# A change to a kernel

A Trainium2 kernel in raw Bass. Each change is traced through the code before it is run; then its result is given, and at the end why.

## The inputs

From the reference program:

~~~python
D_MODEL = 1024
BATCH = 1
SEQ = 256
DEPTH = 2
D_FF = 2816
FFN_RES_SCALE = 0.5
RMS_EPS = 1e-6
PLE_DIM = 256
QBLK = 128
A_HEADS = 8
A_KV_HEADS = 2
A_GROUP = A_HEADS // A_KV_HEADS
A_HEAD_DIM = 64
WINDOW = 128
B_HEADS = 8
B_Q_LORA = 256
B_KV_LORA = 128
B_NOPE_DIM = 64
B_ROPE_DIM = 32
B_V_DIM = 64
ROPE_THETA = 10000.0
C_HEADS = 16
C_HEAD_DIM = 64
FORGET_BIAS_CENTER = 3.0
N_EVEN = (DEPTH + 1) // 2
N_ODD = DEPTH // 2
EVEN_IN_SPLITS = (A_HEADS * A_HEAD_DIM, A_KV_HEADS * A_HEAD_DIM, A_KV_HEADS * A_HEAD_DIM, B_Q_LORA, B_KV_LORA, B_ROPE_DIM)
EVEN_IN_DIM = A_HEADS * A_HEAD_DIM + 2 * A_KV_HEADS * A_HEAD_DIM + B_Q_LORA + B_KV_LORA + B_ROPE_DIM
EVEN_MIX_DIM = A_HEADS * A_HEAD_DIM + B_HEADS * B_V_DIM
ODD_MIX_DIM = C_HEADS * C_HEAD_DIM
ODD_IN_DIM = 3 * ODD_MIX_DIM + C_HEADS
DEPTH_2 = 1
N_MEM = 256
EPS = 1e-6
NEG = -1e30
MOBA_HEADS = 8
MOBA_HD = 64
MOBA_WIDTH = MOBA_HEADS * MOBA_HD
MOBA_BLOCK = 256
MOBA_TOPK = 3
Q_CHUNK = 128
GMLP_GROUPS = 8
def setup_inputs(seed=0):
    out = dict(first_inputs(seed))
    for name, value in second_inputs(seed + 1).items():
        if name != "x":
            out[name + "_2"] = value
    return out
def setup_inputs(seed=0):
    import zlib
    import numpy as np
    out = dict(_drawn_inputs(seed))
    spreads = {}
    factors = {'ple_norm': 2.811,
     'ev_sinks': 3.7,
     'ev_cq_norm': 4.412,
     'ev_ckv_norm': 3.123,
     'norm_mix_g_2': 4.866,
     'gmlp_norm_g_2': 8.0,
     'norm_xa_g_2': 8.0,
     'norm_mem_g_2': 8.0,
     'norm_ffn_g_2': 30.88,
     'final_g_2': 31.968}
    for name, (base, spread) in spreads.items():
        noise = np.random.default_rng([zlib.crc32(name.encode()), seed]).standard_normal(out[name].shape)
        drawn = base * np.exp(spread * noise) if base else spread * noise
        out[name] = __import__('jax').numpy.asarray(drawn.astype(out[name].dtype))
    for name, factor in factors.items():
        out[name] = (out[name] * factor).astype(out[name].dtype)
    return out
~~~

## The kernel

This version passes the check below. Parts that the changes do not touch are left out, as marked.

~~~python
from contextlib import ExitStack
import concourse.bass as bass
from concourse import mybir
import numpy as np
F32 = mybir.dt.float32
F32R = mybir.dt.float32r
U32 = mybir.dt.uint32
BF16 = mybir.dt.bfloat16
ACT = mybir.ActivationFunctionType
ALU = mybir.AluOpType
AX = mybir.AxisListType.X
P = 128
T, D = 256, 1024
NT, KC = T // P, D // P
BLK, UB = 512, 4
# ... lines 16 to 19 left out
HEADS_A, KV_A, DA = 8, 2, 64
HEADS_B, NOPE, ROPE_B, DVB = 8, 64, 32, 64
# ... lines 22 to 33 left out
LEAD = 2
WARM = 10
def units(k, n, width=BLK):
# ... lines 37 to 51 left out
N_UNITS = sum(n for _, n in stream_plan())
def columns(items):
    at, out = 0, {}
# ... lines 55 to 58 left out
GAINS, N_GAINS = columns(
    [(f"{n}{l}", KC) for l in range(DEPTH) for n in ("ffa", "mix", "ffb", "ple")]
    + [("cq", QLORA // P), ("ckv", 1), ("mix2", KC), ("xa", KC), ("mem", KC), ("ffn", KC), ("final", KC), ("bs", G_GRP)])
# ... lines 62 to 67 left out
        at, n = CONSTS[name]
# ... lines 69 to 105 left out
def build(nc, a, stop=None):
    with ExitStack() as ctx:
# ... lines 108 to 111 left out
        pe_done, act_done = Signal(sem("pe_done")), Signal(sem("act_done"))
        dve_done, pool_done = Signal(sem("dve_done")), Signal(sem("pool_done"))
# ... lines 114 to 116 left out
        chunk_loaded = [[sem(f"chunk_loaded{u}_{b}") for b in range(UB - 1)] + [unit_loaded[u]] for u in range(2)]
# ... lines 118 to 138 left out
        bank = [ctx.enter_context(nc.psum_tensor(f"bank{b}", [P, BLK], F32)) for b in range(8)]
# ... lines 140 to 153 left out
        def gain(name, k):
            return gains[:, GAINS[name][0] + k:GAINS[name][0] + k + 1]
        def rstd(t, col=0):
# ... lines 157 to 160 left out
            return h[:, t, k * P:(k + 1) * P]
        def trig(name, half, heads):
            tab = const(name).rearrange("p (t c f) -> p t c f", t=NT, c=2)
            return [tab[:, :, c, :].unsqueeze(2).broadcast_to([P, NT, heads, half]) for c in range(2)]
        def f32(ap):
            return ap.bitcast(F32)
        ident = const("ident")
        last_gained = gated[:, 2:4, :].rearrange("p a b -> p (a b)")
        junk = gated[:, :, :].rearrange("p a b -> p (a b)")
        n_soon = CONSTS["trig_b"][0]
        first, at = {}, 0
        for name, n in stream_plan():
            first[name] = at
            at += n
        stored = list(range(N_UNITS))
        for l in range(DEPTH):
# ... lines 177 to 186 stand in the diff
            elif u >= RING:
                sp.wait_ge(*dve_done["w_lo", u - RING])
            size = P * UB * BLK
            sp.dma_start(raw[:, u % RING, :, :].rearrange("p b n -> p (b n)"),
                         a["w"][stored[u] * size:(stored[u] + 1) * size].rearrange("(p n) -> p n", p=P)).then_inc(unit_loaded[u % RING], 16)
        def split_hi(act, u):
            if u < N_UNITS and u not in plain:
                act.wait_ge(unit_loaded[u % RING], 16 * (u // RING + 1))
                if u >= RING:
                    act.wait_ge(*pe_done["used", u - RING])
                act.activation(w_hi[:, u % RING, :, :], raw[:, u % RING, :, :], ACT.Copy).then_inc(*act_done.mark("w_hi", u))
        def split_lo(e, u):
            if u < N_UNITS and u not in plain:
                e.wait_ge(*act_done["w_hi", u])
                e.tensor_tensor(w_lo[:, u % RING, :, :], raw[:, u % RING, :, :], f32(w_hi[:, u % RING, :, :]),
                                ALU.subtract).then_inc(*dve_done.mark("w_lo", u))
        def load_by_chunks(sp, u, meanwhile=None):
            size = P * UB * BLK
            unit = a["w"][stored[u] * size:(stored[u] + 1) * size].rearrange("(p b n) -> p b n", p=P, b=UB)
            for b in range(UB):
                sp.dma_start(raw[:, u, b, :], unit[:, b, :]).then_inc(chunk_loaded[u][b], 16)
# ... lines 208 to 220 left out
        def take(pe, u):
            pe.wait_ge(*act_done["w_hi", u])
            pe.wait_ge(*dve_done["w_lo", u])
            return u % RING
        def product(pe, out, s, b, width, hi, lo, start, stop):
            pe.matmul(out, hi, w_hi[:, s, b, 0:width], start=start, stop=False)
            pe.matmul(out, hi, w_lo[:, s, b, 0:width], start=False, stop=False)
            return pe.matmul(out, lo, w_hi[:, s, b, 0:width], start=False, stop=stop)
        def transpose_to(pe, out, src):
            return pe.transpose(out, src, ident[0:src.shape[0], 0:src.shape[0]])
# ... lines 231 to 235 left out
        def tensor_lift(pe, key, src, k0, chunks, b):
            for k in range(k0, min(k0 + 2, chunks)):
                for t in range(NT):
                    at = (k - k0) * T + t * P
                    last = transpose_to(pe, bank[b][:, at:at + P], src(t, k))
            last.then_inc(*pe_done.mark("lift", key, k0))
        def scalar_lift(act, key, k0, chunks, b, gain_of, hi):
            act.wait_ge(*pe_done["lift", key, k0])
            for k in range(k0, min(k0 + 2, chunks)):
                act.activation(hi[:, k, :], bank[b][:, (k - k0) * T:(k - k0 + 1) * T], ACT.Copy,
                               scale=gain_of(k) if gain_of else 1.0).then_inc(*act_done.mark("lift_hi", key, k))
            act_done.also("lift_hi", key, k0)
        def vector_lift(dve, key, k0, chunks, b, gain_of, hi, lo):
            dve.wait_ge(*act_done["lift_hi", key, k0])
# ... lines 250 to 258 left out
        def wait_lift(pe, key, k):
            if k % 2 == 0:
                pe.wait_ge(*act_done["lift_hi", key, k])
                pe.wait_ge(*dve_done["lift_lo", key, k])
# ... lines 263 to 271 left out
        def scalar_first(act):
            for k in range(UB):
                act.wait_ge(*pe_done["lift", "ffa0", k])
                act.activation(x_hi[:, k, :], first_lift(k), ACT.Copy,
                               scale=gain("ffa0", k)).then_inc(*act_done.mark("lift_hi", "ffa0", k))
                split_hi_chunk(act, 0, k)
        def vector_first(dve):
            for k in range(UB):
                dve.wait_ge(*act_done["lift_hi", "ffa0", k])
                dve.scalar_tensor_tensor(x_lo[:, k, :], first_lift(k), gain("ffa0", k), f32(x_hi[:, k, :]), ALU.mult,
                                         ALU.subtract).then_inc(*dve_done.mark("lift_lo", "ffa0", k))
                split_lo_chunk(dve, 0, k)
        def scalar_first_rest(act):
            wait_h(act, None, 1)
            scalar_squares(act, "ffa0", h_tile, D, 0)
            for k in (4, 6):
                scalar_lift(act, "ffa0", k, KC, k // 2, lambda k: gain("ffa0", k), x_hi)
# ... lines 289 to 291 left out
            act.wait_ge(*pool_done["rstd", "ffa0"])
        def vector_first_rest(dve):
            vector_mean(dve, "ffa0", D, 0)
            for k in (4, 6):
                vector_lift(dve, "ffa0", k, KC, k // 2, lambda k: gain("ffa0", k), x_hi, x_lo)
# ... lines 297 to 299 left out
            dve.wait_ge(*pool_done["rstd", "ffa0"])
        def wait_first(pe, k):
            if k < UB or k % 2 == 0:
                pe.wait_ge(*act_done["lift_hi", "ffa0", k])
# ... lines 304 to 316 left out
        def pool_root(pool, key, col):
            pool.wait_ge(*dve_done["mean", key])
            pool.tensor_tensor(small[:, col + 4:col + 6], small[:, col + 2:col + 4], const("power"),
                               ALU.pow).then_inc(*pool_done.mark("rstd", key))
        def tensor_normed(pe, key, prev, part, banks=(6, 7, 2, 3)):
            wait_h(pe, prev, part)
            for i in (0, 1):
                tensor_lift(pe, key, h_chunk, 4 * part + 2 * i, KC, banks[2 * part + i])
        def scalar_normed(act, key, part, name, prev, banks=(6, 7, 2, 3)):
            for i in (0, 1):
                scalar_lift(act, key, 4 * part + 2 * i, KC, banks[2 * part + i], lambda k: gain(name, k), x_hi)
            if part:
                wait_h(act, prev, 1)
                scalar_squares(act, key, h_tile, D, 0)
                act.wait_ge(*pool_done["rstd", key])
        def vector_normed(dve, key, part, name, banks=(6, 7, 2, 3)):
            for i in (0, 1):
                vector_lift(dve, key, 4 * part + 2 * i, KC, banks[2 * part + i], lambda k: gain(name, k), x_hi, x_lo)
            if part:
                vector_mean(dve, key, D, 0)
                dve.wait_ge(*pool_done["rstd", key])
        def x_at(first=0):
            return (lambda k: x_hi[:, first + k, :]), (lambda k: x_lo[:, first + k, :])
        def a_at(first=0):
# ... lines 341 to 344 left out
        def tensor_plain_unit(pe, u, operand, ks, pair, width, base, name):
            pe.wait_ge(unit_loaded[u % RING], 16 * (u // RING + 1))
            for t in range(NT):
                for k in ks:
                    last = pe.matmul(bank[pair[t]][:, 0:width], operand(k)[:, t * P:(t + 1) * P],
                                     raw[:, u % RING, base + k - ks[0], 0:width], start=k == ks[0], stop=k == ks[-1])
                last.then_inc(*pe_done.mark("block", *name, t))
            pe_done.also("used", u)
        def tensor_unit(pe, u, operand, chunks, ks, pair, width, base=0, ready=None, between=None, name=None):
            hi, lo = operand
            s = u % RING
            for t in range(NT):
                if t == 1 and between:
                    between()
                for k in ks:
                    if ready and t == 0:
                        ready(k)
                    last = product(pe, bank[pair[t]][:, 0:width], s, base + k - ks[0], width, hi(k)[:, t * P:(t + 1) * P],
                                   lo(k)[:, t * P:(t + 1) * P], k == 0, k == chunks - 1)
                last.then_inc(*pe_done.mark("unit", u, t))
                if name:
                    pe_done.also("block", *name, t)
            pe_done.also("used", u)
        def tensor_to_h(pe, stage, u0, operand, chunks, ready, hand, begun=False):
            for n in range(2):
                pair = ((6, 7) if begun else (4, 5), (0, 1))[n]
                for i, k0 in enumerate(range(0, chunks, UB)):
# ... lines 372 to 377 left out
                    tensor_unit(pe, u, operand, chunks, range(k0, k0 + UB), pair, BLK, ready=ready if n == 0 else None,
                                between=hand if n and chunks == UB else None,
# ... lines 380 to 390 left out
        def tensor_begin(pe, u, att, i):
# ... lines 392 to 397 left out
            if k == UB - 1:
                last.then_inc(*pe_done.mark("unit", u, t))
# ... lines 400 to 407 left out
        def vector_to_h(dve, stage, n, begun=False):
            pair = ((6, 7) if begun else (4, 5), (0, 1))[n]
            for t in range(NT):
                dve.wait_ge(*pe_done["block", stage, n, t])
                cols = h[:, t, n * BLK:(n + 1) * BLK]
                dve.tensor_tensor(cols, bank[pair[t]][:, :], cols, ALU.add).then_inc(*dve_done.mark("h", stage, n, t))
# ... lines 414 to 418 left out
        def tensor_up(pe, key, c, u, between=None, ready=None, meanwhile=None, free=None):
            for i in range(2):
                s = u + i if u + i < 2 else take(pe, u + i)
                for t in range(NT):
# ... lines 423 to 432 left out
                    last.then_inc(*pe_done.mark("unit", u + i, t))
# ... lines 434 to 459 left out
        def tensor_ffn(pe, n, prev, hand):
            def ready(k):
                (wait_first(pe, k) if n == "ffa0" else wait_lift(pe, n, k))
            tensor_up(pe, n, 0, ffn_up(n, 0), lambda: tensor_normed(pe, n, prev, 1), ready)
            for c in range(1, NFC):
                def free(t, c=c):
# ... lines 466 to 482 left out
        def scalar_ffn(act, n, prev, hand):
            def silu(c):
                for t in range(NT):
                    act.wait_ge(*pe_done["up", n, c, t])
                    act.activation(gated[:, 2 * (c % 2) + t, :], bank[gu(c)[t]][:, 0:FC], ACT.Silu,
                                   scale=rstd(t)).then_inc(*act_done.mark("silu", n, c, t))
# ... lines 489 to 555 left out
        def tensor_ple(pe, l, prev, hand):
# ... lines 557 to 564 left out
            for n in range(2):
                for i in range(2):
# ... lines 567 to 570 left out
                    tensor_unit(pe, u, x_at(), KC, range(4 * i, 4 * i + 4), GATE_BANKS[n], BLK,
                                ready=(lambda k: wait_lift(pe, key, k)) if n == 0 else None, name=(key, n) if i else None)
# ... lines 573 to 577 left out
        def scalar_ple(act, l, prev, hand):
            key, g0, p0 = f"ple{l}", first[f"ple_gate{l}"], first[f"ple_proj{l}"]
            def gate(n):
                for t in range(NT):
                    act.wait_ge(*pe_done["block", key, n, t])
                    act.activation(ple_gate[:, t, n * BLK:(n + 1) * BLK], bank[GATE_BANKS[n][t]][:, :], ACT.Sigmoid,
                                   scale=rstd(t)).then_inc(*act_done.mark("ple_gate", l, n, t))
# ... lines 585 to 624 left out
        def tensor_turn(pe, key, src, rows, i, m, b, free=()):
            for signal, name in free:
                pe.wait_ge(*signal[name])
            for j in range(i, i + m):
                for t in range(NT):
                    at = (j - i) * T + t * P
                    last = transpose_to(pe, bank[b][0:rows, at:at + P], src(t, j))
            last.then_inc(*pe_done.mark("turn", key, i))
        def turned_out(e, by, key, i, places, b, scale):
            e.wait_ge(*pe_done["turn", key, i])
            for r0, r1, c0, c1, place in places:
                if by == 0:
                    last = e.activation(place, bank[b][r0:r1, c0:c1], ACT.Copy, scale=scale)
                else:
                    last = e.tensor_scalar(place, bank[b][r0:r1, c0:c1], scale, None, ALU.mult)
            last.then_inc(*(act_done, dve_done)[by].mark("turned", key, i))
        def whole(dst, i, m, rows=P):
            return [(0, rows, 0, m * T, dst[0:rows, i:i + m, :].rearrange("p a b -> p (a b)"))]
# ... lines 643 to 648 left out
        def scale_out(e, t, psum, place, col=0):
            if t == 0:
                return e.activation(place, psum, ACT.Copy, scale=rstd(t, col))
            return e.tensor_scalar(place, psum, rstd(t, col), None, ALU.mult)
        def values_out(e, t, psum, padded, heads, col=0):
# ... lines 654 to 659 left out
        class Attention:
# ... lines 661 to 671 left out
            def soft(self, s):
                nk = len(self.keys(self.steps[s][0])) * P
                src = self.sc[:, s % 2, 0:2 * nk] if self.bias else bank[s % 2][:, 0:2 * nk]
# ... lines 675 to 682 left out
            def tensor_step(self, pe, s):
# ... lines 684 to 705 left out
                if self.at(s - 3):
# ... lines 707 to 711 left out
                    elif self.prev:
                        pe.wait_ge(*dve_done["o_lo", self.prev, 6 + r])
                    pe.wait_ge(*act_done["weights", key, r])
                    for j in range(2):
                        for i, tile in enumerate(tiles):
# ... lines 717 to 792 left out
        def rotate(dve, key, x1, x2, cos, sin, t1, t2):
# ... lines 794 to 802 left out
            dve.tensor_tensor(x2, x2, t1, ALU.add).then_inc(*dve_done.mark("rotated", key))
        def up_to(n):
            return list(range(n + 1))
        N_IN, WB = 1184, NOPE + ROPE_B
        pin, v_a = view(0, NT, N_IN), view(2400, NT, KV_A, 2, P)
        qt_a, kt_a = view(3424, HEADS_A, T), view(5472, 1, T)
        qb, kcat, v_b = view(5728, NT, HEADS_B, WB), view(7264, NT, HEADS_B, WB), view(8800, NT, HEADS_B, P)
        qt_b, kt_b = view(10848, HEADS_B, T), view(12896, HEADS_B, T)
        ex_e, tmp = view(14944, 3, BLK), view(16480, 576)
        sinks = small[:, 64:64 + HEADS_A]
        alibi = one_i.rearrange("p (h k) -> p h k", h=HEADS_A)
        flat_qb = qb.rearrange("p t h d -> p t (h d)")
        att_a = Attention("A", HEADS_A, up_to, lambda hd, n: qt_a[:, hd, n * P:(n + 1) * P], lambda hd: kt_a[:, 0, :],
                          lambda hd, t: v_a[:, t, hd // 4, hd % 2, :], a_at(), shaped(one_j, 2, BLK), ex_e,
                          lambda n, h0: alibi[:, h0:h0 + 2, (P if n == 0 else 0):T], sinks)
        att_b = Attention("B", HEADS_B, up_to, lambda hd, n: qt_b[0:WB, hd, n * P:(n + 1) * P], lambda hd: kt_b[0:WB, hd, :],
                          lambda hd, t: v_b[:, t, hd, :], x_at(4), None, ex_e, prev="A", diagonal=True, base=8)
# ... lines 820 to 826 stand in the diff
            return pin[:, t, 1024:1152]
        def turn_latent(j):
            i = 2 * (j % 4)
# ... lines 830 to 890 stand in the diff
                        pe.wait_ge(*act_done["turned", "kb", 4])
                        pe.wait_ge(*dve_done["turned", "kb", 6])
                    tensor_begin(pe, o0, "A", s - BEGIN)
            for c in range(UB):
                tensor_begun_rest(pe, "mix0", o0 + 1, "B", 1, c)
            tensor_to_h(pe, "mix0", o0, mixed_at(), KC, None, hand, begun=True)
        def out_pin(e, n, t):
            signal = (act_done, dve_done)[t]
            w = min(BLK, N_IN - n * BLK)
            psum = bank[PIN_BANKS[n][t]]
            e.wait_ge(*pe_done["block", "ev", n, t])
            last = scale_out(e, t, psum[:, 0:w], pin[:, t, n * BLK:n * BLK + w])
            if n == 1:
                for side in range(2):
                    last = scale_out(e, t, psum[:, 128:256].rearrange("p (h d) -> p h d", d=64),
                                     v_a[:, t, :, side, side * 64:(side + 1) * 64])
# ... lines 907 to 917 stand in the diff
            last.then_inc(*(act_done, dve_done)[t].mark("kv", n))
        def turn_qa(i):
            return halves(qt_a, i, 2, lambda x: x, lambda x: x + 4)
        def scalar_even(act, prev, hand):
            e0, o0 = first["ev_in"], first["ev_out"]
            split_hi(act, e0 + LEAD)
            scalar_normed(act, "mix0", 1, "mix0", prev)
# ... lines 925 to 957 stand in the diff
                    split_hi(act, o0 + LEAD)
            scalar_to_h(act, o0, KC, hand, ahead=1)
        def vector_even(dve, hand):
            e0, o0 = first["ev_in"], first["ev_out"]
            dve.wait_ge(sinks_loaded, 16)
            dve.tensor_scalar(sinks, sinks, -1.0, None, ALU.mult).then_inc(*dve_done.mark("sinks"))
            split_lo(dve, e0 + LEAD)
            vector_normed(dve, "mix0", 1, "mix0")
# ... lines 966 to 978 stand in the diff
                   *(shaped(tmp[:, 512 + i * 32:512 + (i + 1) * 32], NT, 1, half) for i in range(2)))
            dve.wait_ge(*dve_done["rotated", "k"])
# ... lines 981 to 1006 stand in the diff
                    split_lo(dve, o0 + LEAD)
            vector_project_to_h(dve, "mix0", o0, KC, hand, begun=True, ahead=1)
        def pool_even(pool):
            pool.wait_ge(*dve_done["mid", "ffa0", 3, 1])
            pool.dma_start(one_i, a["alibi"]).then_inc(alibi_loaded, 16)
            pool.dma_start(sinks, a["sinks"].partition_broadcast(P)).then_inc(sinks_loaded, 16)
            pool.memset(qt_a, 0.0)
            pool.memset(v_a, 0.0)
            pool.memset(v_b, 0.0).then_inc(*pool_done.mark("cleared", "even"))
        WC, SC = DC + 2, DC ** -0.5
        q_in, k_in = view(0, NT, HEADS_C, WC), view(2112, NT, HEADS_C, WC)
        values_c = view(4224, NT, HEADS_C, P)
        qt_c, kt_c = view(8320, HEADS_C, T), view(12416, HEADS_C, T)
        ex_c = shaped(one_i[:, 0:3 * BLK], 3, BLK)
        f_raw, bf, zt = shaped(one_i[:, 1536:1664], KC, HEADS_C), one_i[:, 1664:1680], one_i[:, 1680:1936]
# ... lines 1022 to 1024 left out
        def attend_c(half):
            h0 = 8 * half
            return Attention(f"C{half}", 8, up_to, lambda hd, n: qt_c[0:WC, h0 + hd, n * P:(n + 1) * P],
                             lambda hd: kt_c[0:WC, h0 + hd, :], lambda hd, t: values_c[:, t, h0 + hd, :],
                             (a_at(), x_at(4))[half], None, ex_c, prev="C0" if half else None,
                             diagonal=True, base=8 * half)
        att_c = [attend_c(0), attend_c(1)]
        def turn_c(half, j):
            i = 2 * (j % 4)
            src, name, scale, dst = ((q_in, f"qc{half}", SC, qt_c), (k_in, f"kc{half}", 1.0, kt_c))[j // 4]
            return (lambda t, x: src[:, t, 8 * half + x, :]), name, i, j % 4, scale, dst[:, 8 * half:8 * half + 8, :]
        def tensor_turn_c(pe):
# ... lines 1037 to 1039 left out
            for j in range(8):
                src, name, i, b, _, _ = turn_c(0, j)
                free = [((act_done, dve_done)[j % 2], ("turned", turn_c(0, j - 4)[1], i))] if j >= 4 else ()
                tensor_turn(pe, name, src, WC, i, 2, b, free)
        MIX1_BANKS = (0, 2, 1, 3)
        def tensor_odd(pe, prev, hand):
            o0 = first["od_in"]
            def unit(i):
                n, k0 = i // 2, 4 * (i % 2)
                take(pe, o0 + i)
                if n >= 2 and not k0:
                    pe.wait_ge(*act_done["c", (0, 1, 3, 4)[n - 2]])
                    pe.wait_ge(*dve_done["c", (0, 1, 3, 4)[n - 2]])
                tensor_unit(pe, o0 + i, x_at(), KC, range(k0, k0 + 4), PAIRS_C[n], BLK,
                            ready=(lambda k: wait_lift(pe, "mix1", k)) if n == 0 else None,
                            between=(lambda: tensor_normed(pe, "mix1", prev, 1, MIX1_BANKS)) if i == 0 else None,
                            name=("c", n) if k0 else None)
            unit(0)
            unit(1)
            pe.wait_ge(*act_done["f_hi"])
            pe.wait_ge(*dve_done["f_lo"])
            for k in range(KC):
                for i, (w, x) in enumerate(((f_hi, x_hi), (f_lo, x_hi), (f_hi, x_lo))):
# ... lines 1063 to 1065 left out
            unit(2)
# ... lines 1067 to 1070 left out
            unit(3)
# ... lines 1072 to 1077 left out
            unit(4)
            unit(5)
            tensor_turn_c(pe)
            for signal, name in ((act_done, ("turned", "kc0", 4)), (dve_done, ("turned", "kc0", 6)), (act_done, ("c", 2)), (dve_done, ("c", 2))):
                pe.wait_ge(*signal[name])
            for s in range(N_CHAIN):
                if 8 <= s < 12:
                    pe.wait_ge(*act_done["turned", "qc1", 2 * (s - 8)])
                    pe.wait_ge(*dve_done["turned", "kc1", 2 * (s - 8)])
                if s > N_CHAIN - 6 and s < N_CHAIN - 1:
                    tensor_begun_rest(pe, "mix1", first["od_out"] + 1, "C1", 0, s - N_CHAIN + 5)
                att_c[1].tensor_step(pe, s - 8)
                att_c[0].tensor_step(pe, s)
                if s < 6:
                    unit(6 + s)
                if 6 <= s < 10:
# ... lines 1094 to 1096 left out
                    for j in (s - 6, s - 2):
                        src, name, i, _, _, _ = turn_c(1, j)
                        free = [((act_done, dve_done)[j // 4], ("turned", name, i - 2))] if s > 6 else ()
                        tensor_turn(pe, name, src, WC, i, 2, 6 + j // 4, free)
                if BEGIN + 1 <= s < BEGIN + 9:
                    if s == BEGIN + 1:
                        pe.wait_ge(*act_done["turned", "qc1", 6])
                        pe.wait_ge(*dve_done["turned", "kc1", 6])
                    tensor_begin(pe, first["od_out"], "C0", s - BEGIN - 1)
            for c in range(UB):
                tensor_begun_rest(pe, "mix1", first["od_out"] + 1, "C1", 1, c)
            tensor_to_h(pe, "mix1", first["od_out"], mixed_at(), KC, None, hand, begun=True)
        def out_c(e, t, n):
# ... lines 1110 to 1114 left out
            else:
                last = scale_out(e, t, psum.rearrange("p (h d) -> p h d", d=DC), (q_in, k_in)[kind][:, t, h0:h0 + 8, 0:DC])
            last.then_inc(*(act_done, dve_done)[t].mark("c", n))
        def scalar_odd(act, prev, hand):
            o0 = first["od_in"]
            act.wait_ge(wf_loaded, 16)
            act.activation(f_hi[:, :, :], f_raw, ACT.Copy).then_inc(*act_done.mark("f_hi"))
            split_hi(act, o0 + LEAD)
            scalar_normed(act, "mix1", 1, "mix1", prev, MIX1_BANKS)
            act.wait_ge(*pool_done["cleared", "odd"])
            split_hi(act, o0 + 1 + LEAD)
# ... lines 1126 to 1136 left out
            for j in range(0, 8, 2):
                _, name, i, b, scale, dst = turn_c(0, j)
                turned_out(act, 0, name, i, whole(dst, i, 2, WC), b, scale)
            for s in range(N_CHAIN):
# ... lines 1141 to 1146 left out
                if 6 <= s < 10:
                    _, name, i, _, scale, dst = turn_c(1, s - 6)
# ... lines 1149 to 1152 left out
        def vector_odd(dve, hand):
            o0 = first["od_in"]
# ... lines 1155 to 1158 left out
            dve.wait_ge(*pool_done["cleared", "odd"])
# ... lines 1160 to 1187 left out
            for j in range(1, 8, 2):
                _, name, i, b, scale, dst = turn_c(0, j)
                turned_out(dve, 1, name, i, whole(dst, i, 2, WC), b, scale)
            for s in range(N_CHAIN):
# ... lines 1192 to 1197 left out
                if 6 <= s < 10:
                    _, name, i, _, scale, dst = turn_c(1, s - 2)
# ... lines 1200 to 1213 left out
        def pool_odd(pool):
# ... lines 1215 to 1219 left out
            pool.memset(k_in[:, :, :, DC + 1:], 1.0).then_inc(*pool_done.mark("cleared", "odd"))
# ... lines 1221 to 1266 left out
        def tensor_moba(pe, prev, hand):
            m0, mo, gm, kv, o2 = (first[n] for n in ("in2", "moba", "gmlp", "xkv", "out2"))
            def unit(i):
                n, k0 = i // 2, 4 * (i % 2)
                take(pe, m0 + i)
                if n >= 2 and not k0:
                    pe.wait_ge(*act_done["m", n - 2 if n < 4 else n - 1])
                    if n < 4:
                        pe.wait_ge(*dve_done["m", n - 2])
                tensor_unit(pe, m0 + i, x_at(), KC, range(k0, k0 + 4), PAIRS_M[n], BLK,
                            ready=(lambda k: wait_lift(pe, "mix2", k)) if n == 0 else None,
                            between=(lambda: tensor_moba_lift(pe, prev, 1)) if i == 0 else None, name=("m", n) if k0 else None)
            for i in range(8):
                unit(i)
            pe.wait_ge(*dve_done["rotated", "m"])
            for j in range(4):
                src, name, i, _, _ = turn_m(j)
                free = [((act_done, dve_done)[j % 2], ("turned", "qm", i))] if j >= 2 else ()
                tensor_turn(pe, name, src, P, i, 2, j % 2, free)
            for signal, name in ((act_done, ("turned", "km", 0)), (dve_done, ("turned", "km", 2)), (act_done, ("m", 2)), (dve_done, ("m", 2))):
                pe.wait_ge(*signal[name])
# ... lines 1288 to 1312 left out
            def memory_half(n, u, meanwhile=None):
                for i in range(2):
                    take(pe, u + i)
                    tensor_unit(pe, u + i, x_at(), KC, range(4 * i, 4 * i + 4), ((4, 5), (0, 1))[n], BLK,
                                ready=(lambda k: wait_lift(pe, "mem", k)) if n == 0 else None, name=("mem", n) if i else None)
# ... lines 1318 to 1321 left out
            for n in range(2):
# ... lines 1323 to 1328 left out
                tensor_unit(pe, kv + n, a_at(), 4, range(4), MB_BANKS[n], BLK,
                            ready=(lambda k: wait_lift(pe, "uz", k)) if n == 0 else None, name=("mb", n))
# ... lines 1331 to 1337 left out
            for n in range(2):
                for i in range(2):
# ... lines 1340 to 1348 left out
                    tensor_unit(pe, u, x_at(), KC, range(4 * i, 4 * i + 4), ((4, 5), (0, 1))[n], BLK,
                                ready=(lambda k: wait_lift(pe, "gates", k)) if n == 0 else None,
                                between=(lambda: lift_gates(1)) if n == 0 and i == 0 else None,
# ... lines 1352 to 1364 left out
        def scalar_moba(act, prev, hand):
            m0, mo, gm, kv, o2 = (first[n] for n in ("in2", "moba", "gmlp", "xkv", "out2"))
# ... lines 1367 to 1380 left out
            act.wait_ge(*pool_done["cleared", "moba"])
# ... lines 1382 to 1387 left out
            for j in (0, 2):
                _, name, i, scale, places = turn_m(j)
# ... lines 1390 to 1410 left out
            act.wait_ge(*pool_done["rstd", "mem"])
# ... lines 1412 to 1428 left out
        def vector_moba(dve, hand):
            m0, mo, gm, kv, o2 = (first[n] for n in ("in2", "moba", "gmlp", "xkv", "out2"))
# ... lines 1431 to 1434 left out
            dve.wait_ge(*pool_done["rstd", "final1"])
# ... lines 1436 to 1441 left out
            dve.wait_ge(*pool_done["rstd", "mix2"])
# ... lines 1443 to 1454 left out
            dve.wait_ge(*pool_done["cleared", "moba"])
# ... lines 1456 to 1458 left out
            for j in (1, 3):
                _, name, i, scale, places = turn_m(j)
# ... lines 1461 to 1469 left out
            dve.wait_ge(*pool_done["rstd", "v"])
# ... lines 1471 to 1503 left out
            dve.wait_ge(*pool_done["rstd", "mem"])
# ... lines 1505 to 1522 left out
        def pool_moba(pool):
# ... lines 1524 to 1528 left out
            pool.memset(values_m, 0.0).then_inc(*pool_done.mark("cleared", "moba"))
# ... lines 1530 to 1543 left out
        def tensor_cross(pe, prev, hand):
            q0 = first["xq"]
            def second_part():
                pe.wait_ge(*act_done["turned", "kx", 0])
                pe.wait_ge(*dve_done["turned", "kx", 2])
                tensor_normed(pe, "xa", prev, 1, XA_BANKS)
            for i in range(2):
                take(pe, q0 + i)
                tensor_unit(pe, q0 + i, x_at(), KC, range(4 * i, 4 * i + 4), (4, 5), BLK,
                            ready=lambda k: wait_lift(pe, "xa", k),
                            between=second_part if i == 0 else None, name=("xq", 0) if i else None)
# ... lines 1555 to 1557 left out
            for signal, name in ((act_done, ("turned", "qx", 0)), (dve_done, ("turned", "qx", 2))):
                pe.wait_ge(*signal[name])
# ... lines 1560 to 1566 left out
        def scalar_cross(act, prev, hand):
# ... lines 1568 to 1572 left out
            scale_out(act, 0, bank[4][:, :], qn_x[:, 0, :]).then_inc(*act_done.mark("xq"))
# ... lines 1574 to 1580 left out
        def vector_cross(dve, hand):
# ... lines 1582 to 1586 left out
            scale_out(dve, 1, bank[5][:, :], qn_x[:, 1, :]).then_inc(*dve_done.mark("xq"))
# ... lines 1588 to 1633 left out
        def tensor_queries(pe, n):
            for step in range(2):
                if step == 0:
                    free = [(act_done, ("evacuated", n, 0)), (act_done, ("evacuated", n, 1))]
                    free += [(act_done, ("turned", ("peer", n - 1), 0))] if n else []
                else:
                    free = [(act_done, ("turned", ("peer", n - 1), 2))] if n else []
                tensor_turn(pe, ("peer", n), lambda t, i: qn[:, t, (PER * n + i) * P:(PER * n + i + 1) * P], P, 2 * step, 2,
                            step, free)
        def tensor_scores(pe, n):
            pe.wait_ge(*act_done["turned", ("peer", n), 2])
# ... lines 1645 to 1661 left out
        def vector_eight(dve, key, lists, second):
# ... lines 1663 to 1665 left out
            for src, best, _ in lists:
                dve.max(best[:, cols], src).then_inc(*dve_done.mark("max", key, second))
            dve.wait_ge(*dve_done["max", key, second])
            for src, best, at in lists:
                dve.max_index(at[:, cols], best[:, cols], src).then_inc(*dve_done.mark("found", key, second))
            if not second:
                dve.wait_ge(*dve_done["found", key, second])
                for src, best, _ in lists:
                    dve.match_replace(src, best[:, cols], src, NEG * 1e3).then_inc(*dve_done.mark("replaced", key))
# ... lines 1675 to 1817 left out
        def evacuate(act, n):
            for t in range(NT):
                act.wait_ge(*pe_done["block", "wide", n, t])
                psum = bank[PAIRS_P[n % 2][t]][:, :]
                if n < N_BLK:
                    act.activation(qn[:, t, n * BLK:(n + 1) * BLK], psum, ACT.Copy,
                                   scale=rstd(t)).then_inc(*act_done.mark("evacuated", n, t))
                else:
# ... lines 1826 to 1828 left out
                    act.activation(stages[c % N_STAGES][:, t, :], psum, ACT.Gelu_apprx_tanh,
                                   scale=rstd(t)).then_inc(*act_done.mark("evacuated", n, t))
# ... lines 1831 to 1905 left out
        def tensor_peer(pe, prev):
            for s in range(N_SLOTS):
# ... lines 1908 to 1919 left out
                tensor_unit(pe, q0 + s, x_at(), KC, range(k0, k0 + UB), PAIRS_P[n % 2], BLK,
                            ready=(lambda k: wait_lift(pe, "ffn", k)) if n == 0 else None,
# ... lines 1922 to 2015 left out
        def scalar_out(act):
# ... lines 2017 to 2024 left out
            act.wait_ge(*pool_done["last_rstd", 1])
            act.wait_ge(*dve_done["last_gained"])
            act.activation(h[:, 1, out_cols(0)], last_gained, ACT.Copy,
                           scale=small[:, 33:34]).then_inc(*act_done.mark("out", 1, 0))
        def vector_out(dve):
            for t in range(NT):
# ... lines 2031 to 2047 left out
                dve.wait_ge(*pool_done["last_rstd", t])
# ... lines 2049 to 2052 left out
        def pool_out(pool):
            for t in range(NT):
                pool.wait_ge(*dve_done["last_mean", t])
                pool.tensor_tensor(small[:, 32 + t:33 + t], small[:, 30 + t:31 + t], const("power")[:, t:t + 1],
                                   ALU.pow).then_inc(*pool_done.mark("last_rstd", t))
# ... lines 2058 to 2149 left out
        for signal in (pe_done, act_done, dve_done, pool_done):
# ... lines 2151 to 2157 left out
def pack(w, width=BLK):
# ... lines 2159 to 2228 left out
~~~

## The check

Each version is built for the chip and then run in the instruction-level simulator with its race detector on. The run must end, and the outputs must be finite and agree with the reference within bounds. A version can fail by a data race, a semaphore race, a deadlock, NaN or inf, wrong values, a read of memory that it has not written, or a refusal by the build. The simulator fills memory that was never written with NaN and refuses most reads of bytes that still belong to an earlier tile.

## Change 1, to the kernel above

~~~diff
--- before.py
+++ after.py
@@ -177,10 +177,11 @@
             p0 = first[f"ple_proj{l}"]
             stored[p0:p0 + 5] = [p0 + 4] + list(range(p0, p0 + 4))
         e0 = first["ev_in"]
-        stored[e0:e0 + 6] = [e0 + 2, e0 + 3, e0 + 4, e0 + 5, e0, e0 + 1]
+        stored[e0:e0 + 8] = [e0 + 2, e0 + 3, e0 + 4, e0 + 5, e0 + 6, e0 + 7, e0, e0 + 1]
+        UQ, UKV, QUERIES = e0 + 4, e0 + 5, e0 + 6
         g0, m0 = first["gmlp"], first["xkv"]
         stored[g0:g0 + 2], stored[m0:m0 + 2] = [m0, m0 + 1], [g0, g0 + 1]
-        plain = (first["uq"], first["ukv"])
+        plain = (UQ, UKV)
         def load_unit(sp, u):
             if u - RING in plain:
                 sp.wait_ge(*pe_done["used", u - RING])
@@ -820,7 +821,7 @@
         latents = mid[:, :, :].rearrange("p t n -> p (t n)").rearrange("p (k t) -> p k t", t=T)
         def latent(k):
             return latents[:, k, :]
-        PIN_BANKS = ((4, 5), (4, 5), (6, 7))
+        PIN_BANKS = ((1, 2), (4, 5), (6, 7))
         def cq(t, k):
             return pin[:, t, 768 + k * P:768 + (k + 1) * P]
         def ckv(t, k):
@@ -830,61 +831,69 @@
             if j < 4:
                 return (lambda t, k: qb[:, t, k, :]), "qb", i, 6 + j % 2, WB ** -0.5, qt_b
             return (lambda t, k: kcat[:, t, k, :]), "kb", i, 6 + j % 2, 1.0, kt_b
+        def latent_turned(e, j):
+            _, name, i, b, scale, dst = turn_latent(j)
+            turned_out(e, 0 if j < 4 else j % 2, name, i, whole(dst, i, 2, WB), b, scale)
         def tensor_even(pe, prev, hand):
-            e0, uq, ukv, o0 = first["ev_in"], first["uq"], first["ukv"], first["ev_out"]
-            for at, n in enumerate((1, 2, 0)):
+            e0, o0 = first["ev_in"], first["ev_out"]
+            def unit(n, i, u, between=None):
                 pair, width = PIN_BANKS[n], (BLK, BLK, 256)[n]
-                for i in range(2):
-                    u = e0 + 2 * at + i
-                    if n == 0 and i == 0:
-                        pe.wait_ge(*act_done["pin", 1])
-                        pe.wait_ge(*dve_done["pin", 1])
-                    if n == 0 and i == 1:
-                        tensor_lift(pe, "cq", cq, 0, 2, 0)
-                        pe.wait_ge(*act_done["pin", 2])
-                        pe.wait_ge(*dve_done["pin", 2])
-                        tensor_lift(pe, "ckv", ckv, 0, 1, 1)
-                        tensor_turn(pe, "ka", lambda t, i: pin[:, t, 512:640], P, 0, 1, 2)
-                    take(pe, u)
-                    tensor_unit(pe, u, x_at(), KC, range(4 * i, 4 * i + 4), pair, width,
-                                ready=(lambda k: wait_lift(pe, "mix0", k)) if n == 1 else None,
-                                between=(lambda: tensor_normed(pe, "mix0", prev, 1)) if n == 1 and i == 0 else None,
-                                name=("ev", n) if i else None)
+                take(pe, u)
+                tensor_unit(pe, u, x_at(), KC, range(4 * i, 4 * i + 4), pair, width,
+                            ready=(lambda k: wait_lift(pe, "mix0", k)) if n == 1 else None, between=between,
+                            name=("ev", n) if i else None)
+            def turn_q(j):
+                src, name, i, b, _, _ = turn_latent(j)
+                free = [(act_done, ("turned", turn_latent(j - 2)[1], turn_latent(j - 2)[2]))] if j >= 2 else ()
+                tensor_turn(pe, name, src, WB, i, 2, b, free)
+            unit(1, 0, e0, between=lambda: tensor_normed(pe, "mix0", prev, 1))
+            unit(1, 1, e0 + 1)
+            unit(2, 0, e0 + 2)
+            pe.wait_ge(*act_done["pin", 1])
+            pe.wait_ge(*dve_done["pin", 1])
+            tensor_lift(pe, "cq", cq, 0, 2, 0)
+            unit(2, 1, e0 + 3)
             pe.wait_ge(*act_done["lift_hi", "cq", 0])
-            tensor_plain_unit(pe, uq, latent, range(2), (6, 7), 384, 0, ("q", 0))
+            tensor_plain_unit(pe, UQ, latent, range(2), (4, 5), 384, 0, ("q", 0))
+            pe.wait_ge(*act_done["pin", 2])
+            pe.wait_ge(*dve_done["pin", 2])
+            tensor_lift(pe, "ckv", ckv, 0, 1, 1)
+            tensor_turn(pe, "ka", lambda t, i: pin[:, t, 512:640], P, 0, 1, 2)
+            tensor_plain_unit(pe, UQ, latent, range(2), (6, 7), 384, 2, ("q", 1))
+            pe.wait_ge(*act_done["lift_hi", "ckv", 0])
+            for n, pair in enumerate(((4, 5), (6, 7))):
+                pe.wait_ge(*act_done["q", n])
+                pe.wait_ge(*dve_done["q", n])
+                tensor_plain_unit(pe, UKV, latent, range(2, 3), pair, BLK, n, ("kv", n))
+            pe.wait_ge(*act_done["turned", "ka", 0])
+            unit(0, 0, QUERIES)
+            pe.wait_ge(*dve_done["rotated", "q"])
+            pe.wait_ge(*act_done["kv", 1])
+            pe.wait_ge(*dve_done["kv", 1])
+            turn_q(0)
+            turn_q(1)
+            unit(0, 1, QUERIES + 1)
+            turn_q(2)
+            turn_q(3)
             pe.wait_ge(*act_done["pin", 0])
             pe.wait_ge(*dve_done["pin", 0])
             for i, b in ((0, 0), (2, 3)):
                 tensor_turn(pe, "qa", lambda t, i: pin[:, t, i * P:(i + 1) * P], P, i, 2, b)
-            tensor_plain_unit(pe, uq, latent, range(2), (4, 5), 384, 2, ("q", 1))
-            pe.wait_ge(*act_done["lift_hi", "ckv", 0])
-            for n, pair in enumerate(((6, 7), (4, 5))):
-                pe.wait_ge(*act_done["q", n])
-                pe.wait_ge(*dve_done["q", n])
-                tensor_plain_unit(pe, ukv, latent, range(2, 3), pair, BLK, n, ("kv", n))
             pe.wait_ge(*act_done["turned", "qa", 0])
             pe.wait_ge(*dve_done["turned", "qa", 2])
             for s in range(N_CHAIN):
-                if s == 3:
-                    pe.wait_ge(*act_done["kv", 1])
-                    pe.wait_ge(*dve_done["kv", 1])
                 if 8 <= s < 12:
                     pe.wait_ge(*(act_done, dve_done)[s % 2]["turned", "kb", 2 * (s - 8)])
                 if s > N_CHAIN - 6 and s < N_CHAIN - 1:
                     tensor_begun_rest(pe, "mix0", o0 + 1, "B", 0, s - N_CHAIN + 5)
                 att_b.tensor_step(pe, s - 8)
                 att_a.tensor_step(pe, s)
-                if s < 8:
-                    src, name, i, b, _, _ = turn_latent(s)
-                    signal = (act_done, dve_done)[s % 2]
-                    if s == 0:
-                        free = [(dve_done, ("rotated", "q")), (act_done, ("kv", 0))]
-                    elif s == 1:
-                        free = [(dve_done, ("kv", 0))]
+                if s < 4:
+                    src, name, i, b, _, _ = turn_latent(4 + s)
+                    if s < 2:
+                        free = [(act_done, ("turned", "qb", 4 + 2 * s)), (dve_done, ("k_rope",))]
                     else:
-                        free = [(signal, ("turned", turn_latent(s - 2)[1], turn_latent(s - 2)[2]))]
-                    if s == 4:
-                        free += [(dve_done, ("k_rope",))]
+                        free = [((act_done, dve_done)[s % 2], ("turned", "kb", 2 * (s - 2)))]
                     tensor_turn(pe, name, src, WB, i, 2, b, free)
                 if BEGIN <= s < BEGIN + 8:
                     if s == BEGIN:
@@ -907,11 +916,11 @@
             last.then_inc(*signal.mark("pin", n))
         def out_q(e, t, n):
             e.wait_ge(*pe_done["block", "q", n, t])
-            scale_out(e, t, bank[((6, 7), (4, 5))[n][t]][:, 0:384], flat_qb[:, t, n * 384:(n + 1) * 384],
+            scale_out(e, t, bank[((4, 5), (6, 7))[n][t]][:, 0:384], flat_qb[:, t, n * 384:(n + 1) * 384],
                       8).then_inc(*(act_done, dve_done)[t].mark("q", n))
         def out_kv(e, t, n):
             e.wait_ge(*pe_done["block", "kv", n, t])
-            heads = bank[((6, 7), (4, 5))[n][t]][:, :].rearrange("p (h d) -> p h d", d=NOPE + DVB)
+            heads = bank[((4, 5), (6, 7))[n][t]][:, :].rearrange("p (h d) -> p h d", d=NOPE + DVB)
             scale_out(e, t, heads[:, :, 0:NOPE], kcat[:, t, 4 * n:4 * n + 4, 0:NOPE], 16)
             for odd in range(2):
                 last = scale_out(e, t, heads[:, odd:4:2, NOPE:], v_b[:, t, 4 * n + odd:4 * n + 4:2, odd * 64:(odd + 1) * 64], 16)
@@ -925,33 +934,37 @@
             act.wait_ge(*pool_done["cleared", "even"])
             split_hi(act, e0 + 1 + LEAD)
             out_pin(act, 1, 0)
-            split_hi(act, e0 + 2 + LEAD)
             act.wait_ge(*dve_done["pin", 1])
             act.wait_ge(*act_done["pin", 1])
             scalar_squares(act, "cq", lambda t: pin[:, t, 768:1024], QLORA, 8)
-            split_hi(act, e0 + 3 + LEAD)
+            scalar_lift(act, "cq", 0, 2, 0, lambda k: gain("cq", k), latents)
             out_pin(act, 2, 0)
             act.wait_ge(*dve_done["pin", 2])
             act.wait_ge(*act_done["pin", 2])
             act.wait_ge(*act_done["square", "cq", 1])
             scalar_squares(act, "ckv", lambda t: pin[:, t, 1024:1152], KVLORA, 16)
-            scalar_lift(act, "cq", 0, 2, 0, lambda k: gain("cq", k), latents)
+            act.wait_ge(*pool_done["rstd", "cq"])
+            out_q(act, 0, 0)
             scalar_lift(act, "ckv", 0, 1, 1, lambda k: gain("ckv", k), latents[:, 2:3, :])
             turned_out(act, 0, "ka", 0, whole(kt_a, 0, 1), 2, 1.0)
-            out_pin(act, 0, 0)
-            split_hi(act, o0)
+            split_hi(act, QUERIES)
+            out_q(act, 0, 1)
             act.wait_ge(*pool_done["rstd", "ckv"])
-            out_q(act, 0, 0)
-            turned_out(act, 0, "qa", 0, turn_qa(0), 0, DA ** -0.5)
-            out_q(act, 0, 1)
             out_kv(act, 0, 0)
             out_kv(act, 0, 1)
+            split_hi(act, QUERIES + 1)
+            for j in range(2):
+                latent_turned(act, j)
+            split_hi(act, o0)
+            out_pin(act, 0, 0)
+            for j in range(2, 4):
+                latent_turned(act, j)
+            turned_out(act, 0, "qa", 0, turn_qa(0), 0, DA ** -0.5)
             for s in range(N_CHAIN):
                 att_a.scalar_step(act, s)
                 att_b.scalar_step(act, s - 8)
-                if s < 8 and s % 2 == 0:
-                    _, name, i, b, scale, dst = turn_latent(s)
-                    turned_out(act, 0, name, i, whole(dst, i, 2, WB), b, scale)
+                if s in (0, 2):
+                    latent_turned(act, 4 + s)
                 if s == BEGIN:
                     split_hi(act, o0 + 1)
                 if s == N_CHAIN - 4:
@@ -966,13 +979,13 @@
             dve.wait_ge(*pool_done["cleared", "even"])
             split_lo(dve, e0 + 1 + LEAD)
             out_pin(dve, 1, 1)
-            split_lo(dve, e0 + 2 + LEAD)
             vector_mean(dve, "cq", QLORA, 8)
-            split_lo(dve, e0 + 3 + LEAD)
             out_pin(dve, 2, 1)
             vector_mean(dve, "ckv", KVLORA, 16)
             half = ROPE_B // 2
             k4 = pin[:, :, 1152:1184].unsqueeze(2)
+            dve.wait_ge(*pool_done["rstd", "cq"])
+            out_q(dve, 1, 0)
             dve.wait_ge(*act_done["pin", 2])
             dve.wait_ge(*dve_done["pin", 2])
             rotate(dve, "k", k4[:, :, :, 0:half], k4[:, :, :, half:], *trig("trig_b", half, 1),
@@ -981,26 +994,26 @@
             for t in range(NT):
                 dve.tensor_copy(kcat[:, t, :, NOPE:], pin[:, t, 1152:1184].unsqueeze(1).broadcast_to(
                     [P, HEADS_B, ROPE_B])).then_inc(*dve_done.mark("k_rope"))
-            out_pin(dve, 0, 1)
+            split_lo(dve, QUERIES)
+            out_q(dve, 1, 1)
             dve.wait_ge(*pool_done["rstd", "ckv"])
-            out_q(dve, 1, 0)
-            turned_out(dve, 1, "qa", 2, turn_qa(2), 3, DA ** -0.5)
-            split_lo(dve, o0)
-            out_q(dve, 1, 1)
+            out_kv(dve, 1, 0)
+            out_kv(dve, 1, 1)
             dve.wait_ge(*act_done["q", 1])
             dve.wait_ge(*dve_done["q", 1])
             rotate(dve, "q", qb[:, :, :, NOPE:NOPE + half], qb[:, :, :, NOPE + half:], *trig("trig_b", half, HEADS_B),
                    *(shaped(tmp[:, i * 256:(i + 1) * 256], NT, HEADS_B, half) for i in range(2)))
-            out_kv(dve, 1, 0)
-            out_kv(dve, 1, 1)
+            split_lo(dve, QUERIES + 1)
+            split_lo(dve, o0)
+            out_pin(dve, 0, 1)
+            turned_out(dve, 1, "qa", 2, turn_qa(2), 3, DA ** -0.5)
             dve.wait_ge(alibi_loaded, 16)
             dve.wait_ge(*dve_done["sinks"])
             for s in range(N_CHAIN):
                 att_b.vector_step(dve, s - 8)
                 att_a.vector_step(dve, s)
-                if s < 8 and s % 2:
-                    _, name, i, b, scale, dst = turn_latent(s)
-                    turned_out(dve, 1, name, i, whole(dst, i, 2, WB), b, scale)
+                if s in (1, 3):
+                    latent_turned(dve, 4 + s)
                 if s == BEGIN + 1:
                     split_lo(dve, o0 + 1)
                 if s == N_CHAIN - 3:
~~~

### Trace

1. Hunks in order.
   - Storage: `stored[e0:e0+8]` is permuted, UQ = e0+4, UKV = e0+5, QUERIES = e0+6, and `plain` is renamed to match.
   - `PIN_BANKS[0]` moves from (4, 5) to (1, 2).
   - `latent_turned` is new: engine 0 for j < 4, else j % 2.
   - `tensor_even` is reordered. Query unit n=0 goes last, the q banks swap to (4,5),(6,7), kv follows with the same pairs, the qb turns leave the chain, and the `s == 3` wait goes.
   - `out_q` and `out_kv` take the swapped banks.
   - `scalar_even` and `vector_even` are reordered, with new waits on `rstd cq` and splits of QUERIES, QUERIES+1 and o0.

2. Does each slot carry the right weights? Slots e0..e0+3 get stored e0+2..e0+5, as before. e0+4 and e0+5 get stored e0+6 and e0+7, and e0+6 and e0+7 get e0 and e0+1. This is right if uq and ukv are the two units after the six of ev_in. `stream_plan` is not printed. The old code took `first["uq"]` and `first["ukv"]` as single units beside a six-unit ev_in, which agrees with the slice.

3. Ring reuse around the moved plain units; RING is not printed, so 2, 3 and 4 are tried. `load_unit(u)` waits `pe_done["used", u - RING]` if that unit is plain, else `w_lo`.
   - RING = 3: QUERIES waits w_lo of e0+3, QUERIES+1 waits used UQ, o0 waits used UKV.
   - RING = 4: o0 waits used UQ and o0+1 waits used UKV.
   - RING = 2: QUERIES waits used UQ.
   
   `split_hi` adds its own wait on used u-RING before it overwrites `w_hi`, and `split_lo` follows `w_hi`. The splits dropped are e0+4 and e0+5, now plain and consumed from `raw`. Every unit that `take` reads (e0+2, e0+3, QUERIES, QUERIES+1, o0) has a split printed on both engines.

4. UQ is used in two calls and `also("used", u)` is recorded twice. If the first record won, a reload could overtake q 1. The Signal class is left out. The later recording describes completion of the whole unit, and no changed line alters how it is looked up.

5. Banks 4 to 7 on PE.
   - Unit n=1 fills 4 and 5. `wait_ge(*act_done["pin", 1])` and its DVE twin precede the cq lift, hence also q 0 into (4,5).
   - Unit n=2 fills 6 and 7. Both `pin 2` waits precede q 1 into (6,7).
   - kv 0 into (4,5) waits both `q 0`; kv 1 into (6,7) waits both `q 1`. `out_q` and `out_kv` read exactly these pairs.
   - turn_q(0) uses bank 6 and turn_q(1) bank 7, after both `kv 1` waits. That also covers kv 0, since ACT and DVE queues are strict FIFO in the Trainium skill's PSUM text and the marks rise in order.

6. Banks 0 to 3. Bank 0 takes cq earlier than before: is it free? Its earlier reader is the first half of `vector_acc_to_h` in `ffa0`, banks 0 and 2, which DVE runs before the second half. `tensor_normed(..., 1)` begins with `wait_h(pe, prev, part)` and transposes h columns 512 to 1023, which the second half writes. The body of `wait_h` is left out, but the lift needs that data, and it runs inside unit(1, 0), before the cq lift. Banks 2 and 3 hold mix0 chunks 4 to 7; `wait_lift` at k = 4 and 6 waits for both readers in unit(1, 1).

7. Query unit in banks 1 and 2. Bank 1 held the ckv lift (ACT reader) and bank 2 held ka (ACT reader). `pe.wait_ge(*act_done["turned", "ka", 0])` stands just before unit(0, 0, QUERIES); on ACT the ckv lift precedes the ka turn. Between the unit's halves, PE transposes into 6 and 7. A first-matmul flag clears only its own bank, per the Trainium skill's PSUM page, so sums over k = 0..3 in 1 and 2 survive until k = 4..7 add to them. After the mix0 lifts, which `wait_lift` awaits in unit(1, 1), no printed line of the phase writes x_hi or x_lo before the unit ends.

8. Operands of the early q product. `scalar_lift(act, "cq", ...)` writes mid after `pe lift cq`, and PE waits `lift_hi cq`. Matmuls complete in program order, so earlier FFN reads of mid are over by the time ACT passes that lift wait. `out_q` needs `rstd(t, 8)`. Both engines now wait `pool_done["rstd", "cq"]`, a name `pool_root` makes from `vector_mean(dve, "cq", QLORA, 8)`'s key; the Pool call itself is left out.

9. Query turns.
   - turn_q(0) and turn_q(1) read qb after `rotated q`, and DVE rotated only after both `q 1`.
   - turn_q(2) waits ACT `turned qb 0` for bank 6; turn_q(3) waits `qb 2` for bank 7.
   - Chain s=0 writes bank 6 after `qb 4`, plus `k_rope`; s=1 writes bank 7 after `qb 6`; s=2 waits ACT `kb 0`; s=3 waits DVE `kb 2`.
   - Producers: `latent_turned(act, 4)` and 6 at s = 0, 2; `latent_turned(dve, 5)` and 7 at s = 1, 3. Names and engines agree with the waits at s = 8..11: ACT kb 0, DVE kb 2, ACT kb 4, DVE kb 6.
   - All four qb pieces are therefore known to PE by s = 1, before `att_b` starts at s = 8.

10. The removed `s == 3` wait on kv 1 guarded banks and v_b; PE now waits kv 1 before turn_q(0), earlier. The qa turns use banks 0 and 3 after `pin 0`, and the chain starts after qa 0 and qa 2. Those waits also clear banks 1 and 2, whose reader is `out_pin(…, 0, …)`.

11. Could the engines wait in a ring?
    - ACT passes cq, pin 2, q 0, ckv, ka, QUERIES and q 1. For these PE needs pin waits and lift_hi, beside the loads and the splits of e0+2 and e0+3, which stand earlier on ACT and DVE.
    - DVE's split of QUERIES needs ACT's w_hi, which precedes ACT's q 1. DVE then does q 1, which PE's kv 1 needs.
    - ACT's kv 1 leads to w_hi of QUERIES+1. DVE reaches that split after kv 1 and the rotation.
    - ACT's turns 0 and 1 need unit(0,0) and `rotated q`, both earlier on their engines. ACT's split of o0 then releases DVE's split of o0 and `out_pin(dve, 0, 1)`.
    - unit(0,1) needs w_lo of QUERIES+1, ahead of that o0 split.
    - turn_q(2) and turn_q(3) need turns 0 and 1 only.
    
    With RING = 2, loading QUERIES needs q 1 on PE, which waits for nothing behind ACT's split. No cycle forms.

12. Operand legality: the same instructions, with TensorE, ACT and DVE on PSUM and Pool untouched. Tile shapes are unchanged (384, 512 and 256 columns, within one bank).

13. Weighing: no fault was followed to a failure. The riskiest new access is the query unit in banks 1 and 2, closed by the wait on `turned ka 0`. The remaining doubt lies in the omitted stream order and Signal class. The forecast is a pass.

Verdict before the run: it passes the check (chance of passing: 86 in 100).

### Result

The version passed the check.

## Why change 1 passed

A near version failed with a data race:

~~~text
PsumBankConflict: PSUM bank conflict (core 0): PE WRITE(bank4) and the earlier Activation READ(bank4) both use PSUM bank 4, partitions 0-31, and nothing orders them: the earlier instruction is Activation instruction #115 and engine PE is only synchronized with Activation instructions through #112.
Prior Instruction I-12173 : ACT Activation out=[dt.float32@arena_set+8992:[[17408, 128], [256, 2], [1, 64]]] in=[dt.float32@bank4_set+192:[[512, 128], [256, 2], [1, 64]], 0, dt.float32@small_set+20:[[128, 128], [1, 1]], 0] func=ActivationFunctionType.Copy  update:S[act_done]++1
[cut]
~~~

From that version to this one:

~~~diff
--- before.py
+++ after.py
@@ -822,5 +822,5 @@
         def latent(k):
             return latents[:, k, :]
-        PIN_BANKS = ((4, 5), (4, 5), (6, 7))
+        PIN_BANKS = ((1, 2), (4, 5), (6, 7))
         def cq(t, k):
             return pin[:, t, 768 + k * P:768 + (k + 1) * P]
~~~

The easiest break was the query unit, now issued right after the two `kv` products. Those fill (4, 5) and (6, 7), and `unit(0, 0, QUERIES)` runs before PE reaches `pe.wait_ge(*act_done["kv", 1])`. Its banks therefore had to avoid pairs that `out_kv` might still be reading.

`PIN_BANKS = ((1, 2), (4, 5), (6, 7))` ensures that, and `out_pin` reads through the same table. Banks 1 and 2 last held the `ckv` lift and the `ka` turn, both read by ACT. `pe.wait_ge(*act_done["turned", "ka", 0])` stands before the unit, and on ACT the lift precedes the turn.

The near version kept (4, 5). Its message shows an ACT read of bank 4 at offset 192, shape [256, 2], [1, 64], scaled by `small` column 20. That is `out_kv(act, 0, 0)` with `odd` = 1: 128 + 64 = 192, `rstd` column 16 + 4. It is instruction #115, while PE is synchronized only through #112, likely `out_q(act, 0, 1)`, the `q 1` wait. The PE write is not named in the printed part; likely it is the query unit. That two engines need an order on one bank is stated by the message, and the Trainium skill's PSUM page gives the same rule per bank and quadrant.

On a chip. No chip run of this version is shown, and a pass in the simulator leaves that open.

The trace in hindsight. Step 7 decided it: the query unit in banks 1 and 2, closed by the `turned ka 0` wait. Step 5 found the `kv 1` wait before the turns, but did not remark that it comes after `unit(0, 0, QUERIES)`, which is why the pair had to change.

Step 3 is false in "Every unit that `take` reads (e0+2, e0+3, QUERIES, QUERIES+1, o0)": `unit(1, 0, e0)` and `unit(1, 1, e0 + 1)` also call `take`, and their splits are not among the printed lines.

Steps 2, 4, 6 and 8 leaned on left-out lines: `stream_plan`, the Signal class, `wait_h` and the Pool call for `cq`. The pass settles, for the simulator, the order of units and the doubly recorded `used`.

To carry over. When a product is moved behind others that share its PSUM banks, check that the waits on those banks' readers stand before the moved product and not merely later on the same queue; otherwise its banks must be ones whose readers are already awaited.
